# A change to a kernel

A Trainium2 kernel in raw Bass. Each change is traced through the code before it is run; then its result is given, and at the end why.

## The inputs

From the reference program:

~~~python
D_MODEL = 1024
BATCH = 1
SEQ = 256
DEPTH = 2
CTX_LEN = 256
GRID_W = 64
Q_BLOCK = 128
ROPE_THETA = 10000.0
EPS = 1e-6
MLA_HEADS = 6
MLA_Q_RANK = 256
MLA_KV_RANK = 128
MLA_NOPE = 64
MLA_ROPE = 32
MLA_V = 64
MLA_WIDTH = MLA_HEADS * MLA_V
GQA_HEADS = 6
GQA_KV_HEADS = 2
GQA_HEAD_DIM = 64
GQA_WIDTH = GQA_HEADS * GQA_HEAD_DIM
CONV_CH = 256
CONV_K = 31
MIX_WIDTH = MLA_WIDTH + GQA_WIDTH + CONV_CH
L_MLA_KV = 0
L_MLA_KR = L_MLA_KV + MLA_KV_RANK
L_GQA_K = L_MLA_KR + MLA_ROPE
L_GQA_V = L_GQA_K + GQA_KV_HEADS * GQA_HEAD_DIM
KV_COLS = L_GQA_V + GQA_KV_HEADS * GQA_HEAD_DIM
OFF_MLA_Q = 0
OFF_KV = OFF_MLA_Q + MLA_Q_RANK
OFF_GQA_Q = OFF_KV + KV_COLS
OFF_CONV = OFF_GQA_Q + GQA_WIDTH
OFF_GATE = OFF_CONV + 2 * CONV_CH
IN_COLS = OFF_GATE + MIX_WIDTH
N_MIXERS = 3
DA_HEADS = 8
DA_HEAD_DIM = 64
DA_V_DIM = 2 * DA_HEAD_DIM
ROPE_F = DA_HEAD_DIM // 4
FN_GROUPS = 8
FN_GROUP_DIM = D_MODEL // FN_GROUPS
HY_ORDER = 2
HY_EMB = 33
HY_BANDS = (HY_EMB - 1) // 2
def setup_inputs(seed=0):
    out = dict(first_inputs(seed))
    for name, value in second_inputs(seed + 1).items():
        if name != "x":
            out[name + "_2"] = value
    return out
def setup_inputs(seed=0):
    import zlib
    import numpy as np
    out = dict(_drawn_inputs(seed))
    spreads = {}
    factors = {'ctx': 3.001,
     'norm_w': 5.288,
     'b_mod': 4.539,
     'mla_q_norm': 7.526,
     'mla_kv_norm': 8.0,
     'gqa_q_norm': 8.0,
     'gqa_k_norm': 8.0,
     'conv_dw_b': 8.0,
     'conv_ln_w': 8.0,
     'conv_ln_b': 8.0,
     'conv_pw_b': 8.0,
     'norm1_g_2': 8.0,
     'norm2_g_2': 3.69,
     'attn_lq1_2': 5.543,
     'attn_lk1_2': 8.0,
     'attn_subln_g_2': 8.0,
     'fnet_b_o_2': 7.095,
     'final_g_2': 2.839}
    for name, (base, spread) in spreads.items():
        noise = np.random.default_rng([zlib.crc32(name.encode()), seed]).standard_normal(out[name].shape)
        drawn = base * np.exp(spread * noise) if base else spread * noise
        out[name] = __import__('jax').numpy.asarray(drawn.astype(out[name].dtype))
    for name, factor in factors.items():
        out[name] = (out[name] * factor).astype(out[name].dtype)
    return out
~~~

## The kernel

This version passes the check below. Parts that the changes do not touch are left out, as marked.

~~~python
from contextlib import ExitStack
import math
import numpy as np
import concourse.bass as bass
from concourse import mybir
F32 = mybir.dt.float32
F32R = mybir.dt.float32r
I32 = mybir.dt.int32
U32 = mybir.dt.uint32
ALU = mybir.AluOpType
ACT = mybir.ActivationFunctionType
AX_X = mybir.AxisListType.X
P = 128
D = 1024
KT = D // P
LAT = 256
# ... lines 17 to 31 left out
EXPERTS = 8
SLOTS = 96
GROUPS = SLOTS // 32
OVER = 5
# ... lines 36 to 38 left out
RING = 4
FRONT_RING = 3
MOE_RING = 8
# ... lines 42 to 52 left out
FILL = [[(0, 2), (1, 0), (1, 1)], [(1, 2), (2, 0), (2, 1)], [(2, 4), (2, 5), (3, 0), (3, 1), (3, 2)]]
NORM_FILL = {2: [(2, 2)], 3: [(2, 3)], 4: [(3, 3)], 5: [(3, 4)], 6: [(3, 5)]}
# ... lines 55 to 108 left out
def weight_chunks(a):
    def cols(w, c0, c1):
        return [(w[:, c0:c1].rearrange("(k p) n -> p k n", p=P), c1 - c0, 0)]
    def mods(parts):
        out = []
        for m, part in parts:
            w = (a["w_mod"][0], a["w_mod"][1], a["ada_w_2"][0], a["ada_w_2"][1])[m]
            out += [(f"mod{m}.{c}", cols(w, 512 * c, 512 * c + 512)) for c in (2 * part, 2 * part + 1)]
        return out
# ... lines 118 to 127 left out
    qkv = [(f"qkv{c}", cols(a["attn_w_qkv_2"][0], 512 * c, 512 * c + 512)) for c in range(6)]
    wo = [(f"wo{c}", cols(a["attn_w_o_2"][0], 512 * c, 512 * c + 512)) for c in range(2)]
    ff = []
    for c in range(FF_CHUNKS):
        ff.append((f"w1.{c}", cols(a["ff_w1_2"][0], 512 * c, 512 * c + 512)))
        ff.append((f"w3.{c}", cols(a["ff_w3_2"][0], 512 * c, 512 * c + 512)))
# ... lines 134 to 140 stand in the diff
    chunks = weight_chunks(a)
    index = {}
    for i, (name, _) in enumerate(chunks):
        index.setdefault(name, []).append(i)
# ... lines 145 to 151 stand in the diff
    used_last[FRONT_RING] = front
    for i in range(front, len(chunks)):
        slots.append(min(used_last, key=used_last.get))
        used_last[slots[i]] = use_rank(i)
    landed_at, earlier, total, loads = [], [], [0] * RING, [0] * RING
    for i, (_, parts) in enumerate(chunks):
        earlier.append(loads[slots[i]])
        loads[slots[i]] += 1
        total[slots[i]] += 16 * len(parts)
        landed_at.append(total[slots[i]])
    moe_slots = list(range(RING, LATE_SLOT)) + sorted(used_last, key=used_last.get) + [LATE_SLOT]
    with ExitStack() as ctx:
        def sb(name, shape, dt=F32):
            return ctx.enter_context(nc.sbuf_tensor(name, shape, dt))
        def sem(name):
            return ctx.enter_context(nc.semaphore(name))
        S_SCRATCH = 21400
        with ExitStack() as under:
            ring, H, modrow, scratch = [under.enter_context(nc.sbuf_tensor(name, shape, F32)) for name, shape in (
                ("ring", [P, RING * SLOT]), ("H", [P, KT, TOK]), ("modrow", [P, 2, 512]), ("scratch", [P, S_SCRATCH]))]
            X = under.enter_context(nc.sbuf_tensor("X", [P, KT, TOK], F32))
        ring_r, H_r, modrow_r, scratch_r = [sb(name, shape, F32R) for name, shape in (
            ("ring_r", [P, RING * SLOT]), ("H_r", [P, KT * TOK]), ("modrow_r", [P, KT, P]), ("scratch_r", [P, S_SCRATCH]))]
# ... lines 175 to 217 left out
        UP = view(14848, 2, 2, ROW)
# ... lines 219 to 245 left out
        FF_SUM = sb("ff_sum", [P, 3, LAT])
# ... lines 247 to 254 left out
        M0 = (MOE_RING - RING) * SLOT
        H2T = view(M0, 2, D)
        HIDDEN_T = [view(M0 + 2048 + 1536 * i, GROUPS, (4, 3)[i] * P) for i in range(2)]
        ROUTED = view(M0 + 2048, 512)
        flat = "p k t -> p (k t)"
        SIL = H[:, :, :].rearrange(flat)[:, 0:1536].rearrange("p (n c) -> p n c", n=GROUPS)
        HIDDEN = H[:, :, :].rearrange(flat)[:, 1536:3072].rearrange("p (n c) -> p n c", n=GROUPS)
        QUARTER = H[:, :, :].rearrange(flat)[:, 3072:3328]
        HE = modrow[:, :, :].rearrange("p a n -> p (a n)")[:, 0:KT * SLOTS].rearrange("p (k s) -> p k s", k=KT)
        slot_gate = sb("slot_gate", [P, 1])
        slot_next = sb("slot_next", [P, 2])
        slot_row = sb("slot_row", [P, 1], I32)
        result_row = sb("result_row", [P, 1], I32)
        PICK = sb("pick", [P, 2, SLOTS])
        OF_SLOT = sb("of_slot", [P, 2, 3])
        RESULT = H2T[:, 1, :]
        result_rows = nc.dram_tensor("result_rows", (1 + 2 * LAT, D), F32).ap()
# ... lines 272 to 277 stand in the diff
        R0 = M0 + 2048 + 1536 + 1152
        LG = view(R0, 2, 8)
        MX = view(R0 + 16, 2, 8)
# ... lines 281 to 292 left out
        SELR = view(R0 + 170, OVER)
        LISTF = view(R0 + 176, 32)
        OF_EXPERT = sb("of_expert", [P, 2, EXPERTS, 2])
        GW, RESULT_ROWS = OF_EXPERT[:, :, :, 0], OF_EXPERT[:, :, :, 1]
        IXU = sb("IXU", [P, 2, 8], U32)
        LIST = sb("LIST", [1, 32], I32)
        L_PASSES, L_EXTRA, L_OFFSET = 14, 15, 16
        bank = [ctx.enter_context(nc.psum_tensor(f"bank{b}", [P, 512], F32)) for b in range(8)]
        ident = tab[:, T_ID:T_ID + P]
        ones = tab[:, T_ONES:T_ONES + P]
        rot = tab[:, T_ROT:T_ROT + P]
        rot32 = tab[64:96, T_ROT32:T_ROT32 + 32]
        cos, sin = tab[:, T_COS:T_COS + LAT], tab[:, T_SIN:T_SIN + LAT]
# ... lines 306 to 308 left out
        silu_bank = sem("silu_bank")
        silu_done = sem("silu_done")
        mult_bank = sem("mult_bank")
        mult_done = sem("mult_done")
        turned = sem("turned")
        tokens_ready = sem("tokens_ready")
        tokens_taken = sem("tokens_taken")
        select_ready = sem("select_ready")
        select_taken = sem("select_taken")
        gate_set = sem("gate_set")
        down_taken = sem("down_taken")
        quarter_ready = sem("quarter_ready")
        rows_turned = sem("rows_turned")
        weights_landed = [sem(f"weights_landed{s}") for s in range(MOE_RING)]
        weights_used = [sem(f"weights_used{s}") for s in range(MOE_RING)]
# ... lines 324 to 345 left out
        rope_ready = sem("rope_ready")
# ... lines 347 to 367 left out
        pick_ready = sem("pick_ready")
# ... lines 369 to 375 left out
        slot_rows_ready = sem("slot_rows_ready")
# ... lines 377 to 380 left out
        result_stored = sem("result_stored")
        gate_row_stored = sem("gate_row_stored")
        wide_landed = sem("wide_landed")
        chosen_landed = [sem(f"chosen_landed{tt}") for tt in range(2)]
        sum_ready = sem("sum_ready")
# ... lines 386 to 391 stand in the diff
            return TOK if l == 0 else LAT
        def streams(n):
            return [(s, s * LAT, (s + 1) * LAT) for s in range(n // LAT)]
        def attention_steps(units, fill, rope=0):
            sent = 0
            for s in range(units + 3):
# ... lines 398 to 412 left out
                if due:
                    yield "mod first", fill[sent]
# ... lines 415 to 443 left out
        WIDE = (512, 384)
# ... lines 445 to 482 left out
        HALVES1 += [(f"qkv{c}", 0, 256 * half, 256 * half + 256) for c in range(4) for half in range(2)]
        HALVES1 += [(f"qkv{c}", 0, None, half) for c in (4, 5) for half in range(2)]
        OUT1, LAYER1, QKV1 = 11, 15, 30
        WO1 = len(HALVES1)
        HALVES1 += [(f"wo{c}", 0, 256 * half, 256 * half + 256) for c in range(2) for half in range(2)]
# ... lines 488 to 502 left out
            return ring_r[:, o:o + rows * width].rearrange("p (k n) -> p k n", k=rows)
        SPLIT_BEFORE = SPLIT1 + len(FF_HALVES)
        assert len(moe_order()) == 3 * MOE_RING
# ... lines 506 to 511 stand in the diff
        def row(v):
            return v.rearrange("(a d) -> a d", a=1)
        small_loads = [(rows[r:r + src.shape[0], :], src) for r, src in (
# ... lines 515 to 517 left out
            (R_BMOD, a["b_mod"].rearrange("l (r d) -> (l r) d", d=D)),
            (R_ADA, a["ada_b_2"].rearrange("l (r d) -> (l r) d", d=D)))]
        small_loads += [(srows[r:r + src.shape[0], :], src) for r, src in (
# ... lines 521 to 536 left out
        def _(sp):
            sp.dma_start(xin[:, 0:2, :], a["x"][0].rearrange("(t p) d -> p t d", p=P)).then_inc(x_landed, 16)
            sp.dma_start(xin[:, 2:4, :], a["ctx"][0].rearrange("(t p) d -> p t d", p=P)).then_inc(x_landed, 16)
            for i, (_, parts) in enumerate(chunks):
                s = slots[i]
                if earlier[i]:
                    sp.wait_ge(weights_used[s], earlier[i])
                if s == FRONT_RING and earlier[i] == 1:
                    sp.wait_ge(hi_used, WO1)
                if i == len(FIRST) * 2 + 1:
                    sp.dma_start(tab[:, T_FRONT:T_ALL], table[:, T_FRONT:T_ALL]).then_inc(table_rest_landed, 16)
                    for dst, src in late_loads:
                        sp.dma_start(dst, src).then_inc(late_landed, 16)
                for src, width, off in parts:
                    k = src.shape[1]
                    dst = ring[:, s * SLOT + off:s * SLOT + off + k * width].rearrange("p (k n) -> p k n", k=k)
                    sp.dma_start(dst, src).then_inc(weights_landed[s], 16)
            def pass_loads(e, it):
                for c, (kind, st, q) in enumerate(moe_order()):
                    s = moe_slots[c % MOE_RING]
                    sp.wait_ge(weights_used[s], it * 3 + (used_base[s] + c // MOE_RING))
                    sp.dma_start(moe_slot(s, kind, st), moe_source(kind, e, st, q)).then_inc(weights_landed[s], 16)
            with sp.Fori(0, EXPERTS) as e:
                pass_loads(e, e)
            sp.wait_ge(list_ready, 1)
            extra = sp.value_load(LIST[0:1, L_EXTRA:L_EXTRA + 1], min_val=0, max_val=OVER)
            with sp.If(extra > 0):
                with sp.Fori(0, extra) as r:
                    expert = sp.value_load(LIST[0:1, bass.ds(r + EXPERTS, 1)], min_val=0, max_val=EXPERTS - 1)
# ... lines 566 to 569 left out
        def _(pool):
            for dst, src in small_loads[1::2]:
                pool.dma_start(dst, src).then_inc(vectors2_landed, 16)
            nc.gpsimd.memset(UP_FLAT, 0.0).then_inc(zeros_set, 1)
            pool.wait_ge(zeros_set, 1)
            pool.dma_start(token_rows[0:1, :], UP_FLAT[0:1, 0:D]).then_inc(zero_row_stored, 16)
            pool.dma_start(result_rows[0:1, :], UP_FLAT[0:1, 0:D]).then_inc(result_stored, 16)
# ... lines 577 to 582 stand in the diff
            with nc.allow_non_contiguous_dma(reason="one column of 1024 gates becomes a row"):
                pool.dma_start(gate_row.rearrange("o (k p) -> p (o k)", p=P), mod[3][:, 5 * KT:6 * KT, 0])                    .then_inc(gate_row_stored, 16)
            pool.wait_ge(gate_row_stored, 16)
            for wide, row_ in ((GATE_WIDE, gate_row), (FINAL_WIDE, a["final_g_2"].rearrange("(o n) -> o n", o=1))):
# ... lines 587 to 606 stand in the diff
                    r = 1 + LAT * choice + P * tt
                    pool.dma_start(CHOSEN[:, tt, choice, :], result_rows[r:r + P, :]).then_inc(chosen_landed[tt], 16)
        @block.tensor
        def _(pe):
# ... lines 611 to 614 left out
            def product(out_, w, x_, first, last):
                m = nc.tensor.matmul(out_, w, x_, start=first, stop=last)
                if release and not last:
                    m.then_inc(release.pop(0), 1)
                return m
            def split_product(bk, w, both, x_hi, first, last):
                product(bk[:, :].rearrange("p (a n) -> p a n", a=2), w[0], both, first, False)
                return product(bk[:, LAT:2 * LAT], w[1], x_hi, False, last)
# ... lines 623 to 627 left out
            def group(parts, out_of, paced=None):
                b, _ = start()
                for i, (w, x_) in enumerate(parts):
                    if paced is not None:
                        pe.wait_ge(h_ready, paced + i + 1)
                    m = product(out_of(bank[b]), w, x_, i == 0, i == len(parts) - 1)
# ... lines 634 to 646 left out
            def mod_half(mp, half):
                m, part = mp
# ... lines 649 to 773 left out
            def layer1(l):
# ... lines 775 to 805 left out
                scaled = [((g_scale + i) % 8, (g_scale + i) // 8 + 1) for i in range(6)]
# ... lines 807 to 811 left out
                for i in range(1, 6):
                    pe.wait_ge(bank_taken[scaled[i][0]], scaled[i][1])
# ... lines 814 to 825 left out
                pe.wait_ge(bank_taken[scaled[0][0]], scaled[0][1])
# ... lines 827 to 838 left out
                pe.wait_ge(rope_ready, 8 * l + 5)
                score_turns, copy_turns = {}, {}
                for what, u in attention_steps((24, 12)[l], FILL[l], 3):
# ... lines 842 to 853 left out
                    if what == "scores" and u == (12, 6)[l]:
                        pe.wait_ge(rope_ready, 8 * (l + 1))
# ... lines 856 to 980 left out
            pe.wait_ge(rope_ready, 16 + 2 * DA_HEADS)
# ... lines 982 to 1116 left out
            def gather_half(half):
                for k in range(4):
                    for tt in range(2):
                        f = P * (4 * half + k)
                        last = product(bank[5 + half][:, SLOTS * k:SLOTS * k + SLOTS], H2T[:, tt, f:f + P],
                                       PICK[:, tt, :], tt == 0, tt == 1)
                last.then_inc(tokens_ready, 1)
            def select(b):
                for tt in range(2):
                    last = product(bank[b][0:SLOTS, 0:3], PICK[:, tt, :], OF_SLOT[:, tt, :], tt == 0, tt == 1)
                last.then_inc(select_ready, 1)
# ... lines 1128 to 1131 left out
            pe.sem_inc(rows_turned, 1)
            pe.wait_ge(pick_ready, 1)
# ... lines 1134 to 1141 left out
            for c, column in ((0, T_PART), (OVER, T_LIMIT)):
                nc.tensor.matmul(bank[b][0:1, c:c + OVER], tab[0:2 * EXPERTS, column:column + 1],
                                 SELR[0:2 * EXPERTS, :], start=True, stop=True)
            nc.tensor.matmul(bank[b][0:1, 2 * OVER:2 * OVER + 1], tab[0:2 * EXPERTS, T_ONES:T_ONES + 1],
                             OVR[0:2 * EXPERTS, :], start=True, stop=True).then_inc(bank_ready[b], 1)
            for g in range(t.g - 8, t.g):
# ... lines 1148 to 1154 stand in the diff
                    assert what == (kind, st, q), (what, kind, st, q)
                    s, turn = moe_slots[c % MOE_RING], c // MOE_RING
                    pe.wait_ge(weights_landed[s], j * 48 + (landed_base[s] + 16 * (turn + 1)))
                    return s, moe_slot(s, kind, st)
                def tiles(dst, own, other, w, column, last_column, first, last):
                    for g in range(GROUPS):
                        product(dst[32 * g:32 * g + 32, :], own(g), w[:, column:column + dst.shape[-1]], first, last)
                    return product(dst[P - 32:P, :], other, w[:, last_column:last_column + dst.shape[-1]], first, last)
                def up(b0, kind, st, taken, ready, before=lambda r: None, after=lambda q: None):
                    n = WIDE[st]
                    for q in range(4):
                        s, w = moe_chunk(kind, st, q)
                        for r in range(GROUPS):
                            if q == 0:
                                before(r)
                                pe.wait_ge(taken, j * 6 + (3 * st + r + 1))
                            for kl in range(2):
                                k = 2 * q + kl
                                strips = w[:, kl, :].rearrange("p (c s i) -> p s c i", s=4, i=32)
                                for strip in range(4):
                                    m = product(bank[b0 + r][32 * strip:32 * strip + 32, 0:n],
# ... lines 1176 to 1178 left out
                        if q < 3:
                            m.then_inc(weights_used[s], 1)
                        else:
                            release.append(weights_used[s])
                        after(q)
                def turn_tokens():
                    pe.wait_ge(tokens_landed, j * 16 + 16)
                    for half in range(2):
                        pe.wait_ge(silu_done, j * 6 + (7 + half))
                        for k in range(4):
                            f = P * (4 * half + k)
                            last = nc.tensor.transpose(bank[half][:, SLOTS * k:SLOTS * k + SLOTS],
                                                       GATHERED[0:SLOTS, f:f + P], ident[0:SLOTS, 0:SLOTS])
                        last.then_inc(tokens_ready, 1)
                def down(st, q):
                    s, w = moe_chunk("w2", st, q)
                    rows = (4, 3)[st]
                    hidden = HIDDEN_T[st]
                    if q == 0:
                        pe.wait_ge(turned, j * 6 + (3 * st + 6))
                    for i in range(rows):
                        first, last = (st, q, i) == (0, 0, 0), (st, q, i) == (1, 3, rows - 1)
                        def part(g):
                            return hidden[:, g, 32 * (rows * q + i):32 * (rows * q + i) + 32]
                        for r in range(GROUPS):
                            dst = bank[6 + r // 2][:, LAT * (r % 2):LAT * (r % 2) + LAT]
# ... lines 1205 to 1210 stand in the diff
                        pe.wait_ge(pick_ready, 2)
                        select(7)
                up(0, "w1", 0, silu_done, silu_bank, after=first_select if first else lambda q: None)
                pe.wait_ge(pick_ready, j + 3)
                pe.wait_ge(mult_done, j * 6 + 3)
                pe.wait_ge(select_taken, j + 1)
                select(5)
                up(3, "w3", 0, mult_done, mult_bank,
                   lambda r: pe.wait_ge(select_taken, j + 2) if r == GROUPS - 1 else None)
                up(0, "w1", 1, silu_done, silu_bank)
                pe.wait_ge(down_taken, j * 3 + 3)
                down(0, 0)
                down(0, 1)
                up(3, "w3", 1, mult_done, mult_bank)
                down(0, 2)
# ... lines 1226 to 1240 stand in the diff
        def _(act):
            t = Turns()
            chained = [0]
            counts = {"scaled": 0}
            def link(ins):
                chained[0] += 1
                ins.then_inc(act_chain, 1)
                act.wait_ge(act_chain, chained[0])
            act.dma_start(tab[:, 0:T_FRONT], table[:, 0:T_FRONT]).then_inc(table_landed, 16)
            for dst, src in small_loads[::2]:
                act.dma_start(dst, src).then_inc(vectors_landed, 16)
            def take(func, dst, src, b, n, **kw):
                act.wait_ge(bank_ready[b], n + 1)
                nc.scalar.activation(dst, src, func, **kw).then_inc(bank_taken[b], 1)
            def mix_high(k, t0, t1, b, n):
                act.wait_ge(bank_taken[b], n + 1)
                nc.scalar.activation(H_HI[:, k, t0:t1], GATE[:, k, t0:t1], ACT.Copy).then_inc(mix_hi, 1)
            def copy_and_square(dst, dsq, src, b, n):
                act.wait_ge(bank_ready[b], n + 1)
                nc.scalar.activation(dst, src, ACT.Copy)
                nc.scalar.activation(dsq, src, ACT.Square).then_inc(bank_taken[b], 1)
            def mod_step(what, mc):
                b, n = t.next()
                if what == "mod first":
                    take(ACT.Copy, modrow[:, 0, :], bank[b][:, :], b, n)
# ... lines 1266 to 1280 left out
            def norm(i, written, ahead=lambda k: None, after_seed=lambda: None, between=lambda: None):
# ... lines 1282 to 1293 left out
                if i in (1, 3):
                    for s, t0, t1 in streams(n_tok):
                        for k in range(KT):
                            if s == 0 or k < KT - 1:
                                counts["scaled"] += 1
                                act.wait_ge(scaled_ready, counts["scaled"])
# ... lines 1300 to 1306 left out
                for k in range(KT):
                    if k < KT - 1:
                        counts["scaled"] += 1
                        act.wait_ge(scaled_ready, counts["scaled"])
# ... lines 1311 to 1323 left out
            def split1(n):
# ... lines 1325 to 1329 left out
                else:
                    act.wait_ge(weights_used[FRONT_RING], 1)
                nc.scalar.activation(high1(n), raw1(n, ring), ACT.Copy).then_inc(hi_ready, 1)
            def ff_split(n):
# ... lines 1334 to 1337 left out
                nc.scalar.activation(ff_high(n), ff_half(n, ring), ACT.Copy).then_inc(hi_ready, 1)
            def hidden_high(pair):
                if pair >= 0:
                    for i in range(2 * pair, 2 * pair + 2):
                        nc.scalar.activation(HID_HI[:, i, :], HID[:, i, :], ACT.Copy).then_inc(hidden_hi_ready, 1)
            def layer1(l):
                nq = queries(l)
                first = LAYER1 * l
# ... lines 1346 to 1408 left out
                act.wait_ge(rope_ready, 8 * l + 1)
# ... lines 1410 to 1450 left out
            for s in range(2):
                nc.scalar.activation(cond[:, s, :, 2:4], vec[:, :, R_C + 2 * s:R_C + 2 * s + 2],
                                     ACT.Silu).then_inc(cond_ready, 1)
# ... lines 1454 to 1538 left out
            for n, (name, half) in enumerate(FF_HALVES[:FF_OWN]):
                if name.startswith("w1"):
                    ups_ = [t.next(), t.next()]
                    for j, (b, bn) in enumerate(ups_):
# ... lines 1543 to 1545 left out
                        nc.scalar.activation(FF_SUM[:, j, :], bank[b][:, 0:LAT], ACT.Copy).then_inc(part_ready, 1)
                    for j, (b, bn) in enumerate(ups_):
# ... lines 1548 to 1550 left out
                        nc.scalar.activation(SI2[:, j, :], FF_SUM[:, j, :], ACT.Silu).then_inc(silu_ready, 1)
                    hidden_high(n // 2 - 1)
                elif name.startswith("w3"):
                    used = [t.next(), t.next()]
                    for j, (b, bn) in enumerate(used):
                        act.wait_ge(bank_ready[b], bn + 1)
                        nc.scalar.activation(HID[:, n - 1 + j, :], bank[b][:, 0:LAT], ACT.Copy).then_inc(part_ready, 1)
# ... lines 1558 to 1569 left out
            for g in range(KT):
                b, n = t.next()
                take(ACT.Copy, FG[:, g, :, :, 0:UNIQUE],
                     bank[b][:, 0:4 * UNIQUE].rearrange("p (t a c) -> p t a c", t=2, a=2), b, n)
            def mixed_high(g, b, n):
                act.wait_ge(bank_taken[b], n + 1)
                nc.scalar.activation(HN_HI[:, g, :], FF_SUM[:, g % 3, :], ACT.Copy).then_inc(mixed_hi_ready, 1)
            folded = []
            for g in range(KT):
# ... lines 1579 to 1581 left out
                nc.scalar.activation(EVEN[:, g % 2, 0:FOLD], bank[b][:, 0:FOLD], ACT.Copy).then_inc(even_ready, 1)
# ... lines 1583 to 1589 left out
            take(ACT.Copy, ROUTED[:, 0:LAT], bank[b][:, 0:LAT], b, n)
            t.skip(2)
            for i in range(4):
                b, n = t.next()
                take(ACT.Copy, H2T[:, i // 2, 512 * (i % 2):512 * (i % 2) + 512], bank[b][:, :], b, n)
            for i in range(4):
                b, n = t.next()
                take(ACT.Copy, X_ROWS[:, 2 * i:2 * i + 2, :], bank[b][:, :].rearrange("p (a c) -> p a c", a=2), b, n)
# ... lines 1598 to 1600 left out
            def tokens(b0, turn):
                for half in range(2):
                    act.wait_ge(tokens_ready, turn + half)
                    nc.scalar.activation(HE[:, 4 * half:4 * half + 4, :],
                                         bank[b0 + half][:, 0:4 * SLOTS].rearrange("p (k s) -> p k s", k=4),
# ... lines 1606 to 1629 stand in the diff
                nc.scalar.activation(root[:, 1, tt:tt + 1], root[:, 0, tt:tt + 1], ACT.Abs_reciprocal_sqrt,
                                     scale=1.0 / D, bias=tab[:, T_EPS:T_EPS + 1]).then_inc(seed_ready, 1)
            for tt in range(2):
                act.wait_ge(final_root, tt + 1)
                nc.scalar.activation(OUT[:, tt, 0:512], CHOSEN[:, tt, 1, 0:512], ACT.Identity,
# ... lines 1635 to 1641 left out
        def _(dve):
# ... lines 1643 to 1647 left out
            def link(ins):
                chained[0] += 1
                ins.then_inc(dve_chain, 1)
                dve.wait_ge(dve_chain, chained[0])
# ... lines 1652 to 1657 left out
            def bcast(x_, shape, axis):
                return x_.unsqueeze(axis).broadcast_to(shape)
            def mod_step(what, mc):
                if what == "mod first":
                    t.skip(1)
                    return
                m, part = mc
# ... lines 1665 to 1675 left out
            def roots(columns):
# ... lines 1677 to 1681 left out
                v.scalar_tensor_tensor(p_, bank[b][:, 0:columns], EPS, p_, ALU.add, ALU.mult).then_inc(bank_taken[b], 1)
                written(b, n)
                v.scalar_tensor_tensor(r, p_, 1.5, y, ALU.add, ALU.mult).then_inc(root_ready, 1)
            def add_squares(i, k):
# ... lines 1686 to 1689 left out
                total = v.tensor_tensor(squares(i)[:, k, 0:n_tok], squares(i)[:, k, 0:n_tok],
# ... lines 1691 to 1693 left out
                else:
                    total.then_inc(sums_ready, 1)
            def norm(i, x_written):
# ... lines 1697 to 1709 left out
                if i == 6:
                    dve.sem_inc(weights_used[LATE_SLOT], 1)
# ... lines 1712 to 1738 left out
                def low_h(k):
                    dve.wait_ge(h_hi_ready, counts["h hi"] + k + 1)
                    v.scalar_tensor_tensor(HN_LO[:, k, :], H[:, k, 0:LAT], mod[m][:, 3 * KT + k, 0:1],
                                           HN_HI[:, k, :].bitcast(F32), ALU.add, ALU.subtract).then_inc(h_ready, 1)
# ... lines 1743 to 1812 left out
            def rotate(x_, rotated, c_, s_, tmp_, b):
                if counts["rope"]:
                    dve.wait_ge(rope_ready, counts["rope"])
# ... lines 1816 to 1824 left out
            def layer1(l, x_written):
                nq = queries(l)
                ns = nq // LAT
                first = LAYER1 * l
# ... lines 1829 to 1840 left out
                def tap(j):
                    c, i = j // CONV_K, j % CONV_K
                    dst = CONV[:, c, 0:nq].rearrange("p (s t) -> p s t", s=ns)
                    src = UP[:, c, 0:ns, i:i + LAT]
# ... lines 1845 to 1896 left out
                rotate(KR[64:96, 0:LAT], bank[b][64:96, 0:LAT], cos32, sin32, ROTS[64:96, 0:LAT], b)\
                    .then_inc(rope_ready, 1)
# ... lines 1899 to 1901 left out
                v.tensor_copy(KG[64:128, 1, :], KG[0:64, 0, :]).then_inc(rope_ready, 1)
                for j in range(3):
                    b, n = ready()
                    rotate(QG[:, j, 0:LAT], bank[b][:, 0:LAT], cos, sin, ROTS[:, 0:LAT], b).then_inc(rope_ready, 1)
                for c in range(2):
                    b, n = ready()
                    written(*gate)
                    v.scalar_tensor_tensor(GATE[:, 6 + c, 0:nq], bank[b][:, 0:nq],
                                           svec[:, S_PWB + 2 * l + c:S_PWB + 2 * l + c + 1], GATE[:, 6 + c, 0:nq],
                                           ALU.add, ALU.mult).then_inc(bank_taken[b], 1)
# ... lines 1912 to 1918 left out
                for what, u in attention_steps((24, 12)[l], FILL[l], 3):
# ... lines 1920 to 1922 left out
                    if what == "rope":
                        b, n = ready()
                        rotate(QM[64:96, 2 * u:2 * u + 2, 0:LAT], bank[b][64:96, :].rearrange("p (h q) -> p h q", h=2),
                               bcast(cos32, r32, 1), bcast(sin32, r32, 1),
                               CONV[64:96, 0, :].rearrange("p (h q) -> p h q", h=2), b).then_inc(rope_ready, 1)
# ... lines 1928 to 1998 left out
            def rotations(dst, first, number):
                for h in range(first, first + number):
                    b, n = ready()
                    rotate(dst[:, h, 0:LAT], bank[b][:, 0:LAT], cos, sin, ROTS2[:, 0:LAT], b).then_inc(rope_ready, 1)
# ... lines 2003 to 2032 left out
            for what, u in attention_steps(2 * DA_HEADS, FILL[2]):
# ... lines 2034 to 2038 left out
                elif what == "scale":
# ... lines 2040 to 2045 left out
                    v.scalar_tensor_tensor(PR2[:, s, 0, :], PR2[:, s, 0, :], rinv[:, s, 0:1], PR2[:, s, 1, :],
                                           ALU.mult, ALU.add).then_inc(prob_ready, 1)
# ... lines 2048 to 2092 left out
            for s in range(RING, LATE_SLOT):
                dve.sem_inc(weights_used[s], 1)
# ... lines 2095 to 2140 left out
            v.tensor_tensor(MASK[:, :, 0:EXPERTS], OH1, OH2, ALU.add).then_inc(mask_ready, 1)
            dve.wait_ge(mask_ready, 1)
            link(v.tensor_scalar(NMSK, MASK[:, :, 0:EXPERTS], -FAR, FAR, ALU.mult, ALU.add))
            for tt in range(2):
                b, n = ready()
                last = v.tensor_tensor(POSM[:, tt, :], bank[b][:, 0:EXPERTS], NMSK[:, tt, :], ALU.add)
                last.then_inc(bank_taken[b], 1)
                written(b, n)
            for tt in range(2):
                last = v.tensor_scalar(PICK[:, tt, :], iota[:, 0:SLOTS], POSM[:, tt, 0:1], None, ALU.is_equal)
            last.then_inc(pick_ready, 1)
# ... lines 2152 to 2155 left out
            link(v.tensor_scalar(G2, EXD, 1.0, None, ALU.add))
            link(v.reciprocal(G1, G2))
            link(v.tensor_tensor(G2, EXD, G1, ALU.mult))
            for tt in range(2):
                last = v.tensor_scalar(GW[:, tt, :], OH1[:, tt, :], G1[:, tt:tt + 1], None, ALU.mult)
            link(last)
            for tt in range(2):
                last = v.scalar_tensor_tensor(GW[:, tt, :], OH2[:, tt, :], G2[:, tt:tt + 1], GW[:, tt, :],
                                              ALU.mult, ALU.add)
            for tt in range(2):
                last = v.tensor_scalar(RESULT_ROWS[:, tt, :], OH2[:, tt, :], float(LAT),
                                       tab[:, T_ROW + tt:T_ROW + tt + 1], ALU.mult, ALU.add)
            v.tensor_copy(OF_SLOT[:, :, 2], tab[:, T_ROW:T_ROW + 2])
            link(last)
            v.tensor_copy(OF_SLOT[:, :, 0:2], OF_EXPERT[:, :, 0, :]).then_inc(pick_ready, 1)
# ... lines 2171 to 2173 left out
            v.tensor_scalar(SELR[0:2 * EXPERTS, :], iota[0:2 * EXPERTS, 0:OVER], RNK[0:2 * EXPERTS, :],
                            OVR[0:2 * EXPERTS, :], ALU.is_equal, ALU.mult).then_inc(sel_ready, 1)
            link(v.memset(LISTF[0:1, :], 0.0))
            v.tensor_copy(LISTF[0:1, 0:EXPERTS], iota[0:1, 0:EXPERTS])
            b, n = ready()
            v.tensor_copy(LISTF[0:1, EXPERTS:EXPERTS + OVER], bank[b][0:1, 0:OVER])
            v.tensor_copy(LISTF[0:1, L_OFFSET + EXPERTS:L_OFFSET + EXPERTS + OVER], bank[b][0:1, OVER:2 * OVER])
            v.tensor_scalar(LISTF[0:1, L_PASSES:L_PASSES + 1], bank[b][0:1, 2 * OVER:2 * OVER + 1], float(EXPERTS), None,
                            ALU.add)
            v.tensor_copy(LISTF[0:1, L_EXTRA:L_EXTRA + 1], bank[b][0:1, 2 * OVER:2 * OVER + 1])\
                .then_inc(bank_taken[b], 1)
            written(b, n)
            v.tensor_copy(LIST[:, :], LISTF[0:1, :]).then_inc(list_ready, 1)
            dve.wait_ge(select_ready, 1)
# ... lines 2188 to 2198 stand in the diff
                off = dve.value_load(LIST[0:1, bass.ds(j + (L_OFFSET + 1), 1)], min_val=0, max_val=2 * SLOTS)
                for tt in range(2):
                    v.tensor_scalar(PICK[:, tt, :], tab[:, bass.ds(off + T_IOTA, SLOTS)], POSM[:, tt, bass.ds(e, 1)], None,
# ... lines 2202 to 2237 stand in the diff
                mean, y, p_, r = (root[:, i, tt:tt + 1] for i in range(4))
                link(v.scalar_tensor_tensor(p_, y, -0.5 / D, y, ALU.mult, ALU.mult))
                link(v.scalar_tensor_tensor(p_, mean, D * EPS, p_, ALU.add, ALU.mult))
                v.scalar_tensor_tensor(r, p_, 1.5, y, ALU.add, ALU.mult).then_inc(final_root, 1)
                dve.wait_ge(final_root, tt + 1)
                v.tensor_scalar(OUT[:, tt, 512:D], CHOSEN[:, tt, 1, 512:D], r, None, ALU.mult)\
# ... lines 2244 to 2252 left out
def kernel(**inputs):
# ... lines 2254 to 2263 left out
    out = nc.dram_tensor("out_0", (1, LAT, D), F32, kind="ExternalOutput").ap()
    build(nc, aps, table, out)
    r = run(nc, [arrays], core_ids=[0])
    return r.results[0]["out_0"]
~~~

## The check

Each version is built for the chip and then run in the instruction-level simulator with its race detector on. The run must end, and the outputs must be finite and agree with the reference within bounds. A version can fail by a data race, a semaphore race, a deadlock, NaN or inf, wrong values, a read of memory that it has not written, or a refusal by the build. The simulator fills memory that was never written with NaN and refuses most reads of bytes that still belong to an earlier tile.

## Change 1, to the kernel above

~~~diff
--- before.py
+++ after.py
@@ -134,7 +134,7 @@
     ff += [(f"w2.{m}", cols(a["ff_w2_2"][0], P * m, P * m + P)) for m in range(KT)]
     fo = [(f"fo{c}", cols(a["fnet_w_o_2"][0], 512 * c, 512 * c + 512)) for c in range(2)]
     return (mods(FIRST) + inner0 + mods(FILL[0]) + out0 + inner1 + mods(FILL[1]) + out1
-            + mods(NORM_FILL[2]) + mods(NORM_FILL[3]) + qkv + mods(FILL[2][:4]) + wo + mods(FILL[2][4:])
+            + mods(NORM_FILL[2]) + mods(NORM_FILL[3]) + qkv + mods(FILL[2]) + wo
             + mods(NORM_FILL[4]) + ff
             + fo[:1] + mods(NORM_FILL[5]) + fo[1:] + mods(NORM_FILL[6]))
 def build(nc, a, table, out, dumps=None):
@@ -145,7 +145,7 @@
     front = index["qkv5"][0] + 1
     def use_rank(i):
         name = chunks[i][0]
-        behind = FILL[2][-1] if name.startswith("wo") else NORM_FILL[5][-1] if name == "fo0" else None
+        behind = NORM_FILL[5][-1] if name == "fo0" else None
         return i if behind is None else index[f"mod{behind[0]}.{2 * behind[1] + 1}"][0] + 0.5 + i / 1000
     slots = list(range(RING)) + [(i - RING) % FRONT_RING for i in range(RING, front)]
     used_last = {slots[i]: i for i in range(front)}
@@ -272,6 +272,8 @@
         X_ROWS = X[:, :, LAT:TOK]
         GATE_WIDE, FINAL_WIDE = X[:, 0:4, 0:LAT], X[:, 4:8, 0:LAT]
         CHOSEN = view(4096, 2, 2, D)
+        CHOSEN_SLOT = RING + 1
+        PICK_ROWS = FF_SUM[:, 0, :]
         GATHERED = H2T[:, 0, :]
         gate_row = nc.dram_tensor("gate_row", (1, D), F32).ap()
         token_rows = nc.dram_tensor("token_rows", (1 + LAT, D), F32).ap()
@@ -386,6 +388,10 @@
         final_root = sem("final_root")
         final_ready = sem("final_ready")
         final_rest_ready = sem("final_rest_ready")
+        rows_zeroed = sem("rows_zeroed")
+        picks_turned = sem("picks_turned")
+        picks_ready = sem("picks_ready")
+        combined = sem("combined")
         stored = sem("stored")
         block = ctx.enter_context(nc.Block())
         def queries(l):
@@ -506,6 +512,7 @@
         LAST_SLOT = moe_slots[(len(moe_order()) - 1) % MOE_RING]
         used_base = loads + [1] * (MOE_RING - RING)
         landed_base = total + [0] * (MOE_RING - RING)
+        COMBINED = (4, 5, 2, 3)
         def pass_done(j):
             return weights_used[LAST_SLOT], j * 3 + (used_base[LAST_SLOT] + 3)
         OUT = view(0, 2, D)
@@ -577,6 +584,10 @@
             pool.wait_ge(zero_row_stored, 16)
             pool.wait_ge(result_stored, 16)
             nc.gpsimd.memset(UP_FLAT, 0.0).then_inc(pads_clear, 1)
+            pool.wait_ge(rope_ready, 1)
+            for i in range(2 * LAT // P):
+                pool.dma_start(result_rows[1 + P * i:1 + P * i + P, :], token_rows[0:1, :].broadcast_to([P, D]))\
+                    .then_inc(rows_zeroed, 16)
             pool.wait_ge(rows_turned, 1)
             for tt in range(2):
                 pool.dma_start(token_rows[1 + P * tt:1 + P * tt + P, :], H2T[:, tt, :]).then_inc(rows_stored, 16)
@@ -587,20 +598,26 @@
                 pool.dma_start(wide, row_.broadcast_to([P, D]).rearrange("p (a c) -> p a c", c=LAT)).then_inc(wide_landed, 16)
             pool.wait_ge(rows_stored, 32)
             pool.wait_ge(list_ready, 1)
-            passes = pool.value_load(LIST[0:1, L_PASSES:L_PASSES + 1], min_val=EXPERTS, max_val=EXPERTS + OVER)
-            with pool.Fori(0, passes) as j:
+            extra = pool.value_load(LIST[0:1, L_EXTRA:L_EXTRA + 1], min_val=0, max_val=OVER)
+            end = extra + (EXPERTS - 1)
+            pool.wait_ge(rows_zeroed, 16 * (2 * LAT // P))
+            def gather_tokens(j):
                 pool.wait_ge(slot_rows_ready, j + 1)
                 pool.sem_inc(row_turn, 1)
                 pool.indirect_dma_start(GATHERED[0:SLOTS, :], None, token_rows[:, :],
                                         bass.IndirectOffsetOnAxis(ap=slot_row[0:SLOTS, 0:1], axis=0))\
                     .then_inc(tokens_landed, 16)
+            with pool.Fori(0, end) as j:
+                gather_tokens(j)
                 pool.wait_ge(down_taken, j * 3 + 6)
                 pool.sem_inc(row_turn, 1)
                 pool.indirect_dma_start(result_rows[:, :],
                                         bass.IndirectOffsetOnAxis(ap=result_row[0:SLOTS, 0:1], axis=0),
                                         RESULT[0:SLOTS, :], None)\
                     .then_inc(result_stored, 16)
-            pool.wait_ge(result_stored, passes * 16 + 16)
+            gather_tokens(end)
+            pool.wait_ge(result_stored, end * 16 + 16)
+            pool.wait_ge(weights_used[CHOSEN_SLOT], end * 3 + (used_base[CHOSEN_SLOT] + 3))
             pool.sem_inc(row_turn, 1)
             for tt in range(2):
                 for choice in range(2):
@@ -1148,7 +1165,7 @@
                 pe.wait_ge(bank_taken[g % 8], g // 8 + 1)
             for primed in (silu_done, turned, down_taken):
                 pe.sem_inc(primed, 3)
-            def expert_pass(j, first=False):
+            def expert_pass(j, first=False, may_end=False):
                 order = iter(enumerate(moe_order()))
                 def moe_chunk(kind, st, q):
                     c, what = next(order)
@@ -1205,6 +1222,18 @@
                             m = tiles(dst, part, part(r), w[:, i, :], LAT * r, LAT * GROUPS, first and r != 1,
                                       last and r != 0)
                     m.then_inc(weights_used[s], 1)
+                def turn_picks():
+                    for tt in range(2):
+                        last = nc.tensor.transpose(bank[2][0:SLOTS, P * tt:P * tt + P], PICK[:, tt, :], ident)
+                    last.then_inc(picks_turned, 1)
+                def combine():
+                    pe.wait_ge(picks_ready, j + 1)
+                    for half in range(2):
+                        pe.wait_ge(down_taken, j * 3 + (4 + 2 * half))
+                        for tt in range(2):
+                            product(bank[COMBINED[2 * half + tt]][:, :],
+                                    PICK_ROWS[0:SLOTS, P * tt:P * tt + P], RESULT[0:SLOTS, 512 * half:512 * half + 512],
+                                    True, True).then_inc(combined, 1)
                 pe.wait_ge(tokens_taken, j * 2 + 2)
                 def first_select(q):
                     if q == 0:
@@ -1226,15 +1255,19 @@
                 down(0, 3)
                 turn_tokens()
                 for q in range(4):
+                    if q == 3 and may_end:
+                        turn_picks()
                     down(1, q)
                 assert not release
+                if may_end:
+                    combine()
             for e in range(EXPERTS):
-                expert_pass(e, e == 0)
+                expert_pass(e, e == 0, e == EXPERTS - 1)
             pe.wait_ge(list_ready, 1)
             extra = pe.value_load(LIST[0:1, L_EXTRA:L_EXTRA + 1], min_val=0, max_val=OVER)
             with pe.If(extra > 0):
                 with pe.Fori(0, extra) as r:
-                    expert_pass(r + EXPERTS)
+                    expert_pass(r + EXPERTS, may_end=True)
                 pe.nop()
             turn_log["pe"] = t.g
         @block.scalar
@@ -1606,24 +1639,34 @@
                                          ACT.Copy).then_inc(tokens_taken, 1)
             tokens(5, 1)
             act.wait_ge(list_ready, 1)
-            passes = act.value_load(LIST[0:1, L_PASSES:L_PASSES + 1], min_val=EXPERTS, max_val=EXPERTS + OVER)
-            with act.Fori(0, passes) as j:
-                def silu(st):
-                    for r in range(GROUPS):
-                        act.wait_ge(silu_bank, j * 6 + (3 * st + r + 1))
-                        act.wait_ge(mult_done, j * 6 + (3 * st + r + 1))
-                        nc.scalar.activation(SIL[:, r, 0:WIDE[st]], bank[r][:, 0:WIDE[st]], ACT.Silu)\
-                            .then_inc(silu_done, 1)
-                silu(0)
-                silu(1)
-                tokens(0, j * 2 + 3)
+            extra = act.value_load(LIST[0:1, L_EXTRA:L_EXTRA + 1], min_val=0, max_val=OVER)
+            end = extra + (EXPERTS - 1)
+            def silu(j, st):
+                for r in range(GROUPS):
+                    act.wait_ge(silu_bank, j * 6 + (3 * st + r + 1))
+                    act.wait_ge(mult_done, j * 6 + (3 * st + r + 1))
+                    nc.scalar.activation(SIL[:, r, 0:WIDE[st]], bank[r][:, 0:WIDE[st]], ACT.Silu)\
+                        .then_inc(silu_done, 1)
+            def quarters(j):
                 act.wait_ge(*pass_done(j))
                 for r in range(GROUPS):
                     nc.scalar.activation(QUARTER[32 * r:32 * r + 32, :],
                                          bank[6 + r // 2][P - 32:P, LAT * (r % 2):LAT * (r % 2) + LAT],
                                          ACT.Copy).then_inc(quarter_ready, 1)
+            with act.Fori(0, end) as j:
+                silu(j, 0)
+                silu(j, 1)
+                tokens(0, j * 2 + 3)
+                act.sem_inc(picks_ready, 1)
+                quarters(j)
+            silu(end, 0)
+            silu(end, 1)
+            tokens(0, end * 2 + 3)
+            act.wait_ge(picks_turned, extra + 1)
+            nc.scalar.activation(PICK_ROWS[0:SLOTS, :], bank[2][0:SLOTS, 0:2 * P], ACT.Copy).then_inc(picks_ready, 1)
+            quarters(end)
             for tt in range(2):
-                act.wait_ge(sum_ready, tt + 1)
+                act.wait_ge(sum_ready, 3 + tt)
                 nc.scalar.activation(OUT[:, tt, :], CHOSEN[:, tt, 0, :], ACT.Square, accum_out=root[:, 0, tt:tt + 1])\
                     .then_inc(squares_ready, 1)
                 act.wait_ge(squares_ready, KT * 7 + tt + 1)
@@ -2188,11 +2231,40 @@
             v.tensor_copy(slot_next[0:SLOTS, :], bank[7][0:SLOTS, 0:2]).then_inc(select_taken, 1)
             dve.sem_inc(mult_done, 3)
             dve.wait_ge(list_ready, 1)
-            passes = dve.value_load(LIST[0:1, L_PASSES:L_PASSES + 1], min_val=EXPERTS, max_val=EXPERTS + OVER)
-            with dve.Fori(0, passes) as j:
+            extra = dve.value_load(LIST[0:1, L_EXTRA:L_EXTRA + 1], min_val=0, max_val=OVER)
+            end = extra + (EXPERTS - 1)
+            def set_gate(j):
                 dve.wait_ge(select_taken, j + 1)
                 dve.wait_ge(down_taken, j * 3 + 3)
                 v.tensor_copy(slot_gate[0:SLOTS, :], slot_next[0:SLOTS, 0:1]).then_inc(gate_set, 1)
+            def select_next(j):
+                dve.wait_ge(select_ready, j + 2)
+                v.tensor_copy(slot_row[0:SLOTS, :], bank[5][0:SLOTS, 2:3]).then_inc(slot_rows_ready, 1)
+                v.tensor_copy(slot_next[0:SLOTS, :], bank[5][0:SLOTS, 0:2]).then_inc(select_taken, 1)
+            def multiply(j):
+                for st in range(2):
+                    for r in range(GROUPS):
+                        dve.wait_ge(mult_bank, j * 6 + (3 * st + r + 1))
+                        dve.wait_ge(silu_done, j * 6 + (3 * st + r + 4))
+                        dve.wait_ge(turned, j * 6 + (3 * st + r + 1))
+                        v.tensor_tensor(HIDDEN[:, r, 0:WIDE[st]], SIL[:, r, 0:WIDE[st]], bank[3 + r][:, 0:WIDE[st]],
+                                        ALU.mult).then_inc(mult_done, 1)
+                        dve.wait_ge(mult_done, j * 6 + (3 * st + r + 4))
+                        v.transpose(HIDDEN_T[st][:, r, :], HIDDEN[:, r, 0:WIDE[st]]).then_inc(turned, 1)
+            def result(c, n, src):
+                v.scalar_tensor_tensor(RESULT[0:SLOTS, LAT * c:LAT * (c + n)].rearrange("p (a c) -> p a c", a=n),
+                                       src.rearrange("p (a c) -> p a c", a=n), slot_gate[0:SLOTS, 0:1],
+                                       GATE_WIDE[0:SLOTS, c:c + n, :], ALU.mult, ALU.mult).then_inc(down_taken, 1)
+            def results(j):
+                dve.wait_ge(gate_set, j + 1)
+                dve.wait_ge(*pass_done(j))
+                dve.wait_ge(wide_landed, 32)
+                result(0, 2, bank[6][0:SLOTS, :])
+                result(2, 1, bank[7][0:SLOTS, 0:LAT])
+                dve.wait_ge(quarter_ready, j * 3 + 3)
+                result(3, 1, QUARTER[0:SLOTS, :])
+            with dve.Fori(0, end) as j:
+                set_gate(j)
                 dve.wait_ge(result_stored, j * 16 + 16)
                 v.tensor_copy(result_row[0:SLOTS, :], slot_next[0:SLOTS, 1:2])
                 e = dve.value_load(LIST[0:1, bass.ds(j + 1, 1)], min_val=0, max_val=EXPERTS - 1)
@@ -2202,36 +2274,30 @@
                                     ALU.is_equal)
                 v.tensor_copy(OF_SLOT[:, :, 0:2], OF_EXPERT[:, :, bass.ds(e, 1), :].rearrange("p t e c -> p t (e c)"))\
                     .then_inc(pick_ready, 1)
-                dve.wait_ge(select_ready, j + 2)
-                v.tensor_copy(slot_row[0:SLOTS, :], bank[5][0:SLOTS, 2:3]).then_inc(slot_rows_ready, 1)
-                v.tensor_copy(slot_next[0:SLOTS, :], bank[5][0:SLOTS, 0:2]).then_inc(select_taken, 1)
-                for st in range(2):
-                    for r in range(GROUPS):
-                        dve.wait_ge(mult_bank, j * 6 + (3 * st + r + 1))
-                        dve.wait_ge(silu_done, j * 6 + (3 * st + r + 4))
-                        dve.wait_ge(turned, j * 6 + (3 * st + r + 1))
-                        v.tensor_tensor(HIDDEN[:, r, 0:WIDE[st]], SIL[:, r, 0:WIDE[st]], bank[3 + r][:, 0:WIDE[st]],
-                                        ALU.mult).then_inc(mult_done, 1)
-                        dve.wait_ge(mult_done, j * 6 + (3 * st + r + 4))
-                        v.transpose(HIDDEN_T[st][:, r, :], HIDDEN[:, r, 0:WIDE[st]]).then_inc(turned, 1)
-                def result(c, n, src):
-                    v.scalar_tensor_tensor(RESULT[0:SLOTS, LAT * c:LAT * (c + n)].rearrange("p (a c) -> p a c", a=n),
-                                           src.rearrange("p (a c) -> p a c", a=n), slot_gate[0:SLOTS, 0:1],
-                                           GATE_WIDE[0:SLOTS, c:c + n, :], ALU.mult, ALU.mult).then_inc(down_taken, 1)
-                dve.wait_ge(gate_set, j + 1)
-                dve.wait_ge(*pass_done(j))
-                dve.wait_ge(wide_landed, 32)
-                result(0, 2, bank[6][0:SLOTS, :])
-                result(2, 1, bank[7][0:SLOTS, 0:LAT])
-                dve.wait_ge(quarter_ready, j * 3 + 3)
-                result(3, 1, QUARTER[0:SLOTS, :])
+                select_next(j)
+                multiply(j)
+                results(j)
+            set_gate(end)
+            dve.sem_inc(pick_ready, 1)
+            select_next(end)
+            multiply(end)
             wide = "p (a c) -> p a c"
             for tt in range(2):
+                total, other = (CHOSEN[:, tt, i, :].rearrange(wide, a=4) for i in range(2))
+                dve.wait_ge(chosen_landed[tt], 32)
+                link(v.tensor_tensor(total, total, other, ALU.add))
+                link(v.tensor_tensor(total, total, X_ROWS[:, 4 * tt:4 * tt + 4, :], ALU.add))
+            dve.wait_ge(result_stored, end * 16 + 16)
+            results(end)
+            for half in range(2):
+                for tt in range(2):
+                    part = CHOSEN[:, tt, 0, 512 * half:512 * half + 512]
+                    i = 2 * half + tt
+                    dve.wait_ge(combined, extra * 4 + (i + 1))
+                    v.tensor_tensor(part, part, bank[COMBINED[i]][:, :], ALU.add).then_inc(sum_ready, 1)
+            for tt in range(2):
                 total, scaled = (CHOSEN[:, tt, i, :].rearrange(wide, a=4) for i in range(2))
-                dve.wait_ge(chosen_landed[tt], 32)
-                link(v.tensor_tensor(total, total, scaled, ALU.add))
-                v.tensor_tensor(total, total, X_ROWS[:, 4 * tt:4 * tt + 4, :], ALU.add).then_inc(sum_ready, 1)
-                dve.wait_ge(sum_ready, tt + 1)
+                dve.wait_ge(sum_ready, 3 + tt)
                 v.tensor_tensor(scaled, total, FINAL_WIDE, ALU.mult).then_inc(moe_added, 1)
             for tt in range(2):
                 dve.wait_ge(seed_ready, counts["roots"] + tt + 1)
~~~

### Trace

1. Hunks in order.
 - `weight_chunks`: all of `FILL[2]` loads before `wo`. `use_rank`: the `wo` exception goes.
 - New names: `CHOSEN_SLOT = 5`, `PICK_ROWS = FF_SUM[:, 0, :]` ([128, 256]), `COMBINED = (4, 5, 2, 3)`, and semaphores `rows_zeroed`, `picks_turned`, `picks_ready`, `combined`.
 - Pool: four zero-fill DMAs to `result_rows`; loop count `end = extra + 7`; a last gather without a scatter; a wait on slot 5.
 - PE: `turn_picks` into bank 2 and `combine` into banks 4, 5, 2, 3, in passes with `may_end`.
 - ACT and DVE: loops of `end` passes and a peeled last pass. `sum_ready` now rises four times.

2. Weight ring. After qkv5 come 10 mod chunks m0..m9, then wo0 and wo1. The slots run a, b, c, 3, a, b, c, 3, a, b, c, 3, because `used_last[FRONT_RING] = front` ranks slot 3 after the other three. wo0 therefore waits for the use of m6 and wo1 for m7. Before the change they waited for m4 and m5. Could ACT split `wo` before it serves the fourth mod, closing a cycle? The lines that place those splits within the attention steps are left out, so this cannot be settled from print. `landed_at`, `earlier`, `used_base` and `landed_base` are all computed from the new list. m3 is still the second load of slot 3, so `hi_used, WO1` guards the same chunk.

3. Zero fill. Each DMA writes 128 rows, i = 0..3, rows 1..512, which matches `(1 + 2 * LAT, D)`. The source row 0 of `token_rows` is complete after `zero_row_stored` 16. Pool waits `rows_zeroed` 64 before the first scatter; that is the full sum of four DMAs, so early completions of one cannot stand in for another. Later stores to `token_rows` touch rows 1 and up. `rope_ready` 1 only delays the DMAs, and DVE raises it without needing them. Rows of the last pass, never scattered, now read zero.

4. Trip counts. With extra = 0, end = 7: seven loop trips plus pass 7. With extra = 2, end = 9: trips 0..8 plus pass 9. PE runs 8 static passes plus `extra`, the same total. Scatters: `end`, so `result_stored` reaches 16 + 16*end, exactly Pool's and DVE's `end * 16 + 16`. DVE reads `LIST[j + 1]` up to index `end`, at most 12, clear of 14 and 15.

5. Peeled select. PE in pass `end` waits `pick_ready` end + 3. Two increments precede the loop and `end` come in it; `dve.sem_inc(pick_ready, 1)` supplies the last. Is `PICK` rewritten under a reader? No write happens in pass `end`, so it still holds that pass's own picks, written in trip end - 1. `select_next(end)` raises `select_taken` to end + 2, which PE's `select_taken, j + 2` needs. `slot_next` is overwritten only after `set_gate(end)` has copied the gate. `gather_tokens(end)` fetches the same rows again, and `tokens_landed` reaches end*16 + 16 for `turn_tokens`. Harmless.

6. `turn_picks` writes bank 2, partitions 0..95, columns 0..255. Has ACT left bank 2? `turn_tokens` only covers `silu_done` up to 6j + 8, which is bank 1. But `down(1, 0)` waits `turned` 6j + 9; the transpose behind that increment follows a multiply that waited `silu_done` 6j + 9, ACT's last read of bank 2. `turn_picks` comes at q == 3, after it. The operands are SBUF [128, 96] and the 128x128 identity, with PSUM output, legal for TensorE.

7. DVE's next write of `PICK` in a non-final `may_end` pass: `results(j)` waits `pass_done(j)`, raised by `down(1, 3)` behind the transposes. The Trainium skill's TensorE page states that matmuls start and complete in program order, so the transposes have read `PICK` by then.

8. `picks_turned` rises once in each of passes 7..end, extra + 1 in all: ACT's wait. `picks_ready` is raised `end` times in the loop and once by the copy, so PE in pass 7 with extra = 2 needs 8 and gets it from trip 7's `sem_inc`; pass 9 needs 10 and gets it only from the activation. In pass 7 of that case `combine` reads `FF_SUM[:, 0]` without picks. Is it unwritten? The feed-forward lines `FF_SUM[:, j, :], bank[b][:, 0:LAT], ACT.Copy` filled all its partitions, and the products are discarded.

9. `combine`: lhsT [96, 128], rhs [96, 512], output [128, 512], exactly one bank. The product sends slot rows to their token rows, and empty slots have a zero pick column. Half 0 waits `down_taken` 3j + 4, after `result(0, 2)` wrote columns 0..511; half 1 waits 3j + 6. The prime of 3 makes both exact. Banks 3..5 were last read by the multiplies, finished by `turned` 6j + 9, and by the copies of bank 5 that raised `select_taken`. Bank 2 is overwritten only after `picks_ready`. DVE reads bank 4 or 5 while PE writes others, and each bank read waits its own `combined` value, extra*4 + 1..4; four increments per `may_end` pass give that base.

10. `RESULT` in a following pass is rewritten only after `pass_done(j + 1)`, later on PE than `combine` of pass j. The last scatter's read is closed by DVE's `result_stored, end * 16 + 16` before `results(end)`.

11. `CHOSEN = view(4096, 2, 2, D)` spans scratch floats 4096..8191. With `SLOT` 4096, slot 5 is that span; `SLOT`'s own line is left out, but 4 slots below `M0` and a [P, 8, 512] chunk fit it. Slot 5 is chunk 1, 9, 17 of a pass, if `LATE_SLOT` is above 5. Chunk 17 is w3, st 1, q 3; its count goes through `release` to a matmul of `down(0, 2)`, later in PE order. The total is 1 + 3(end + 1) = end*3 + 4, Pool's value. No weight load follows in the last pass, so CHOSEN can land early.

12. Cycle check: DVE waits `chosen_landed` after `multiply(end)`. Pool needs the last gather and slot 5; PE needs only `mult_done` and `turned`, already issued by DVE, to reach `down(0, 2)`. ACT's pick copy needs `picks_turned`, issued before `down(1, 3)`, and precedes `quarters(end)`. DVE's `results(end)` then proceeds. No cycle.

13. Tail. The additions on `total` are linked, which meets the skill's warning that the DRAIN after every VectorE op does not make a read after write safe. The `part` additions take one PSUM input each. `sum_ready` 3 means both halves of tt = 0, and 4 both of tt = 1; ACT and DVE wait `3 + tt`. `OUT` at 0..2047 lies in slot 4, idle by then. `row_turn` has no printed waiter.

14. Weighing. No fault follows from the printed lines. The riskiest new access is the bank 2 transpose, closed by `pe.wait_ge(turned, j * 6 + (3 * st + 6))` in `down(1, 0)`; next is CHOSEN over slot 5, closed by the `weights_used[CHOSEN_SLOT]` wait. What remains open is the unseen place of the `wo` splits against the later loads. The forecast is that the version passes.

Verdict before the run: it passes the check (chance of passing: 80 in 100).

### Result

The version failed with a data race.

~~~text
RaceCondition: Single-core race (core 0)
WRITE(slot_next) without proper synchronization with prior op READ(slot_next) which is DVE instruction #1429, but this WRITE is only synchronized with DVE instructions through #1428.
Prior Instruction I-18728 : DVE TensorCopy wait:S[down_taken]>=R[DVE_tmp_18725] out=[dt.float32@slot_gate_set:[[1, 96], [1, 1]]] in=[dt.float32@slot_next_set:[[2, 96], [1, 1]]]  update:S[gate_set]++1
Current Instruction I-18734 : DVE TensorCopy out=[dt.float32@slot_next_set:[[2, 96], [1, 2]]] in=[dt.float32@bank5_set:[[512, 96], [1, 2]]]  update:S[select_taken]++1
~~~

## Trying a fix

The message pairs two DVE copies: I-18728, DVE #1429, is `set_gate(end)` reading `slot_next`; I-18734 is the second copy of `select_next(end)`, writing it. DVE's waits cover completions only through #1428. In a loop trip the `OF_SLOT` copy, issued after the reads, raises `pick_ready`; PE's `select(5)` waits for that and raises `select_ready`, so the write follows them. In the peeled pass `dve.sem_inc(pick_ready, 1)` replaces that copy and does not wait for #1429. `select_ready` then proves nothing about the read, contrary to step 5. The repair must order that read before the write. `gate_set` rises on #1429 itself and reaches `end + 1`, so a wait there suffices. ACT's `sem_inc(picks_ready, 1)` carries no such duty: `turned` and PE order protect its banks.

~~~diff
--- before.py
+++ after.py
@@ -2279,4 +2279,5 @@
                 results(j)
             set_gate(end)
+            dve.wait_ge(gate_set, end + 1)
             dve.sem_inc(pick_ready, 1)
             select_next(end)
~~~

The loop raises `gate_set` `end` times and the peeled copy once, so `end + 1` requires #1429 to be complete before `pick_ready` rises and before `slot_next` is written. The copy needs only earlier counts, so the wait closes no cycle; `results(end)` already waits for the same value. The risk is a second fault hidden behind this one, in the `CHOSEN` overlap, the combine banks or the left-out lines. Their printed counts agree, which favours a pass. Chance of passing: 84 in 100.

The patched version passed the check.

The pass confirms that waiting for the count which the peeled gate copy raises restores the missing order; the patched version was not run on a chip. It cures the fault and keeps the whole change. It gives up only letting the bare `pick_ready` increment run before that copy completes. The same wait after the increment, still ahead of `select_next(end)`, would also order the read before the overwrite. No left-out line was guessed at.

## Why change 1 failed

The rule comes from the message: on VectorE, a later write needs a wait or an explicit drain that covers the completion of the prior read. The Trainium skill's PSUM page adds that an increment on a trailing nop, a sequencer instruction like the `sem_inc` here, is not a completion signal. Before the change, the increment of `pick_ready` on the copy into `OF_SLOT` carried that completion to the overwrite.

On a chip, harm is unlikely (not run): the skill gives VectorE a strict FIFO queue, and the copy into `slot_row` stands between read and write. Its measured same-engine hazard is a read after a write.

The trace in hindsight. Step 5 went wrong: "`slot_next` is overwritten only after `set_gate(end)` has copied the gate." It took the order of issue on VectorE for completion and named no wait. It also treated `dve.sem_inc(pick_ready, 1)` as merely supplying the missing count. Asking which completed instruction raises `pick_ready` in each form of the pass would have found the pair. The wait in `results(end)` stood in print too, but it comes after the overwrite.

Step 2 also has a false detail, unrelated to the failure. `used_last[FRONT_RING] = front` ties slot 3 with the slot that m0 took, and `min` returns the earlier key of the dictionary, so the slots run a, b, c, a, 3, b, c, a, 3, b, c, a. The second load of slot 3 is m4, not m3, before and after the change; that wo0 waits for m6 and wo1 for m7 still holds. Step 12 says that PE needs only `mult_done` and `turned` from DVE to reach `down(0, 2)`; pass `end` also waits for `pick_ready`, `select_taken` and `down_taken`. DVE raises those before its `chosen_landed` wait too, so they close no cycle.

The counts in step 5 hold, as do those of steps 4, 8 and 11 when redone. Step 14 ranked the bank 2 transpose as riskiest, when the write of `slot_next` had lost its order. The `wo` splits that it left open raised no fault in the patched version.

To carry over. When a peeled iteration replaces a compute instruction's semaphore increment with a bare `sem_inc`, list every earlier read and write that the old increment ordered. Find another completion wait or an explicit drain before each buffer is next overwritten or, after a write, read, on the same engine too, matmuls on TensorE apart.
